# A change to a kernel

A Trainium2 kernel in Tile for eight cores. Each change is traced through the code before it is run; then its result is given, and at the end why.

## The inputs

From the reference program:

~~~python
D_MODEL = 1024
BATCH = 1
SEQ = 128
DEPTH = 1
DEC_BATCH = 1
DEC_SEQ = 512
PAST_LEN = 128
GRID_W = 64
N_DIFF_HEADS = 4
DIFF_HEAD_DIM = 64
ATT_WIDTH = N_DIFF_HEADS * 2 * DIFF_HEAD_DIM
N_FOURIER_GROUPS = 4
FOURIER_GROUP_DIM = 128
FOURIER_WIDTH = N_FOURIER_GROUPS * FOURIER_GROUP_DIM
MIX_WIDTH = ATT_WIDTH + FOURIER_WIDTH
IN_WIDTH = 3 * ATT_WIDTH + FOURIER_WIDTH
ROPE_BASE = 10000.0
Q_BLOCK = 128
N_PEER_HEADS = 8
PEER_KEY_DIM = 256
N_KEYS = 128
N_EXPERTS = N_KEYS * N_KEYS
PEER_TOPK = 16
TOKEN_BLOCK = 128
EPS = 1e-6
kernel_name = "hybrid_diffattn_fnet_peer_dit_step"
_drawn_inputs = setup_float32
def setup_float32(seed: int = 0) -> dict:
    key = jax.random.key(0)
    ks = jax.random.split(key, 24)
    f32 = jnp.float32
    nrm = lambda k, shp, sc: jax.random.normal(k, shp, f32) * sc
    D = D_MODEL
    cshape = (DEC_BATCH, DEPTH, PAST_LEN, N_DIFF_HEADS, 2 * DIFF_HEAD_DIM)
    return {
        "x_prompt": nrm(ks[0], (BATCH, SEQ, D), 1.0),
        "x_sample": nrm(ks[1], (DEC_BATCH, DEC_SEQ, D), 1.0),
        "cache_k": nrm(ks[2], cshape, 1.0),
        "cache_v": nrm(ks[3], cshape, 1.0),
        "c": nrm(ks[4], (DEC_BATCH, D), 1.0),
        "c_ctx": nrm(ks[5], (D,), 1.0),
        "w_mod": nrm(ks[6], (DEPTH, D, 6 * D), D ** -0.5),
        "b_mod": nrm(ks[7], (DEPTH, 6 * D), 0.01),
        "norm1_g": 1.0 + nrm(ks[8], (DEPTH, D), 0.05),
        "w_in": nrm(ks[9], (DEPTH, D, IN_WIDTH), D ** -0.5),
        "lam_q1": nrm(ks[10], (DEPTH, DIFF_HEAD_DIM), 0.1),
        "lam_k1": nrm(ks[11], (DEPTH, DIFF_HEAD_DIM), 0.1),
        "lam_q2": nrm(ks[12], (DEPTH, DIFF_HEAD_DIM), 0.1),
        "lam_k2": nrm(ks[13], (DEPTH, DIFF_HEAD_DIM), 0.1),
        "subln_g": 1.0 + nrm(ks[14], (DEPTH, 2 * DIFF_HEAD_DIM), 0.05),
        "w_fourier": nrm(ks[15], (DEPTH, N_FOURIER_GROUPS, FOURIER_GROUP_DIM, FOURIER_GROUP_DIM), FOURIER_GROUP_DIM ** -0.5),
        "w_out": nrm(ks[16], (DEPTH, MIX_WIDTH, D), MIX_WIDTH ** -0.5),
        "norm2_g": 1.0 + nrm(ks[17], (DEPTH, D), 0.05),
        "w_query": nrm(ks[18], (DEPTH, D, N_PEER_HEADS * PEER_KEY_DIM), D ** -0.5),
        "sub_keys": nrm(ks[19], (DEPTH, N_PEER_HEADS, 2, N_KEYS, PEER_KEY_DIM // 2), (PEER_KEY_DIM // 2) ** -0.5),
        "expert_u": nrm(ks[20], (DEPTH, N_EXPERTS, D), D ** -0.5),
        "expert_v": nrm(ks[21], (DEPTH, N_EXPERTS, D), 0.5),
        "final_g": 1.0 + nrm(ks[22], (D,), 0.05),
    }
def setup_float32(seed=0):
    import zlib
    import numpy as np
    out = dict(_drawn_inputs(seed))
    spreads = {}
    factors = {'lam_q1': 5.712}
    for name, (base, spread) in spreads.items():
        noise = np.random.default_rng([zlib.crc32(name.encode()), seed]).standard_normal(out[name].shape)
        drawn = base * np.exp(spread * noise) if base else spread * noise
        out[name] = __import__('jax').numpy.asarray(drawn.astype(out[name].dtype))
    for name, factor in factors.items():
        out[name] = (out[name] * factor).astype(out[name].dtype)
    return out
def setup_inputs():
    return {k: jnp.asarray(v).astype(jnp.bfloat16) for k, v in setup_float32(0).items()}
~~~

## The kernel

This version passes the check below. Parts that the changes do not touch are left out, as marked.

~~~python
import numpy as np
import concourse.bass as bass
from concourse import mybir
from concourse.kernels.custom_comms.mesh import tile_mesh_einops_device
BF = mybir.dt.bfloat16
F32 = mybir.dt.float32
I32 = mybir.dt.int32
U16 = mybir.dt.uint16
A = mybir.AluOpType
ACT = mybir.ActivationFunctionType
AX = mybir.AxisListType
ALL = [list(range(8))]
EPS = 1e-6
LAM_INIT = 0.2
# ... lines 15 to 29 left out
def _tables():
# ... lines 31 to 36 left out
    rope = np.stack([np.cos(ang).T, np.sin(ang).T], 0)
    rope = np.concatenate([rope, rope], axis=1)
# ... lines 39 to 49 left out
    t1 = np.arange(128)
# ... lines 51 to 56 left out
    pq = np.arange(64) // 4
    ones = np.ascontiguousarray((pq[:, None] == pq[None, :]).astype(np.float32) / 1024.0)
    return _bf(rope), _bf(const), _bf(dft), _bf(dfp), _bf(iota), ones
def kernel(tc, ins, outs):
# ... lines 61 to 63 left out
    d_const = nc.inline_tensor(const_np, name="c_const")
# ... lines 65 to 73 left out
    V, S, G, T, SP = nc.vector, nc.scalar, nc.gpsimd, nc.tensor, nc.sync
    ET = mybir.EngineType
    def act(out, in_, func, **k):
        return S.activation(out, in_, func, **k)
    def gate(dma, after):
        tc.add_manual_dep(dma.ins, after.ins.name, mybir.DependencyInfo(mybir.DependencyClass.Sync, mybir.DependencyReason.DATA), reason="order loads behind an exchange")
    import contextlib
    es = contextlib.ExitStack()
    with es:
        pers = es.enter_context(tc.sbuf_pool(name="pers", bufs=1))
        psA = es.enter_context(tc.psum_pool(name="psA", bufs=2))
        psB = es.enter_context(tc.psum_pool(name="psB", bufs=4))
        es.enter_context(tc.manual_schedule(engines={ET.PE, ET.Activation, ET.DVE, ET.SP}))
        def big(name):
            return psA.tile([128, 2, 512], F32, name=name, tag="big")
        def small(shape, dt, name):
            return psB.tile(shape, dt, name=name, tag="small")
        UT = pers.tile([128, 8, 2048], BF, name="UT", tag="ut")
        big32 = pers.tile([128, 16, 1024], BF, name="big32", tag="wq")
        WQ = big32[:].rearrange("p (d a) c -> p d (a c)", a=2)
        cst = pers.tile([128, 512], BF, name="cst")
        ident = cst[:, 0:128]
        rotm = cst[:, 128:256]
        cdm = cst[:, 256:384]
        nsd = cst[:, 384:512]
        skT = pers.tile([128, 16, 128], BF, name="skT")
        modall = pers.tile([128, 48, 2], F32, name="modall")
        vecT = pers.tile([128, 31], F32, name="vecT")
        g2c = pers.tile([64, 3, 256], BF, name="g2c")
        ones4 = pers.tile([64, 64], F32, name="ones4")
        x1 = pers.tile([80, 1024], F32, name="x1")
        nhalf = pers.tile([128, 1], F32, name="nhalf")
# ... lines 106 to 111 stand in the diff
            V.tensor_scalar(tmp, ss, 1.0 / n, EPS, op0=A.mult, op1=A.add)
            G.tensor_tensor(out, tmp, nhalf[0:out.shape[0], :], op=A.pow)
        with tc.sbuf_pool(name="front", bufs=1) as fr, tc.sbuf_pool(name="fr2", bufs=2) as fr2:
            f0cm = tc.sbuf_pool(name="f0", bufs=1)
            f0 = f0cm.__enter__()
# ... lines 117 to 123 stand in the diff
            xsm = xs[bass.ds(sh * 256, 256), :].rearrange("(a p) d -> p a d", p=128)
# ... lines 125 to 140 stand in the diff
            SP.dma_start(out=xt[:, 3, :], in_=xso[:, 1])
            wi = fr.tile([128, 8, 4, 128], BF, name="wi")
            wiv = ins["w_in"][0].rearrange("(a p) (f h c) -> p a f h c", p=128, f=4, h=4)
            wi_dma = []
            for f in (1, 0, 2, 3):
                wi_dma.append(SP.dma_start(out=wi[:, :, f, :], in_=wiv[:, :, f, bass.ds(hh, 1), :].rearrange("p a h c -> p a (h c)")))
            rp = fr.tile([128, 2, 512], BF, name="rp")
            rpv = d_rope[:, :, :].rearrange("k p t -> p k t")
            SP.dma_start(out=rp[:, :, 0:256], in_=rpv[:, :, bass.ds(sh * 256, 256)])
            SP.dma_start(out=rp[:, :, 256:512], in_=rpv[:, :, bass.ds(oh * 256, 256)])
            ck = fr.tile([128, 128], BF, name="ck")
            cv = fr.tile([128, 128], BF, name="cv")
            SP.dma_start(out=ck[:], in_=ins["cache_k"][0, 0, :, 0, :])
            SP.dma_start(out=cv[:], in_=ins["cache_v"][0, 0, :, 0, :])
            lq = f0.tile([128, 4, 64], BF, name="lq")
            for i, n in enumerate(("lam_q1", "lam_k1", "lam_q2", "lam_k2")):
                SP.dma_start(out=lq[:, i, :], in_=ins[n][0:1, :].partition_broadcast(128))
            wf = fr.tile([128, 128], BF, name="wf")
            SP.dma_start(out=wf[:], in_=ins["w_fourier"][0, 0])
            DT = fr.tile([128, 4, 2, 256], BF, name="DT")
            SP.dma_start(out=DT[:, 0:2], in_=d_dft[bass.ds(sh, 1), bass.ds(sh * 256, 256)].rearrange("o (a p) k t -> p (o a) (k t)", p=128))
            SP.dma_start(out=DT[:, 2:4], in_=d_dft[bass.ds(sh, 1), bass.ds(oh * 256, 256)].rearrange("o (a p) k t -> p (o a) (k t)", p=128))
# ... lines 163 to 168 left out
            for a in range(0, 8, 2):
                SP.dma_start(out=big32[:, a:a + 2, :], in_=uv[:, a:a + 2, :])
            for a in range(8):
                SP.dma_start(out=UN[8 + a], in_=uv[:, 8 + a, :])
            xo = fr.tile([80, 1024], BF, name="xo")
            skn = fr.tile([128, 16, 128], BF, name="skn")
            V.memset(nhalf[:], -0.5)
            G.iota(io4[:], pattern=[[0, 4], [1, 128]], base=0, channel_multiplier=0)
            th = f0.tile([128, 2, 8], F32, name="th")
            act(th[:], cc[:], ACT.Tanh, scale=0.5)
            V.tensor_scalar(th[:], th[:], 0.5, 0.5, op0=A.mult, op1=A.add)
            sf = f0.tile([128, 2, 8], F32, name="sf")
            V.tensor_tensor(sf[:], th[:], cc[:], op=A.mult)
            sc = f0.tile([128, 8, 4], BF, name="sc")
            scv = sc[:].rearrange("p j c -> p c j")
            V.tensor_copy(scv[:, 0:2], sf[:])
            V.tensor_tensor(scv[:, 2:4], sf[:], scv[:, 0:2], op=A.subtract)
            xT = fr.tile([128, 8, 768], BF, name="xT")
            ss = fr.tile([128, 5], F32, name="ss")
            rs = fr.tile([128, 5], F32, name="rs")
            rt = fr.tile([128, 5], F32, name="rt")
            cols = {0: (0, 128), 1: (128, 256), 2: (384, 512), 3: (512, 640), 4: (256, 384)}
# ... lines 191 to 200 stand in the diff
                for d in range(8):
                    T.transpose(pt[:, d, :], xn[:, d * 128:(d + 1) * 128], ident)
                XN[t] = pt
# ... lines 204 to 215 stand in the diff
            pm = small([128, 6, 4], F32, "pmod")
            for ct in range(6):
                for j in range(8):
                    T.matmul(pm[:, ct, :], wm[:, j, ct * 128:(ct + 1) * 128], sc[:, j, :], start=(j == 0), stop=(j == 7))
            modc = f0.tile([128, 12], F32, name="modc")
            mc3 = modc[:].rearrange("p (a c) -> p a c", c=2)
            V.tensor_tensor(mc3, pm[:, :, 0:2], vecT[:, 16:22].unsqueeze(2).broadcast_to([128, 6, 2]), op=A.add)
# ... lines 223 to 252 stand in the diff
            S.copy(kT[:, 0:128], pck[:])
            V.tensor_tensor(lj[:], lqv[:, :, 0, :], lqv[:, :, 1, :], op=A.mult)
            V.tensor_reduce(ld[:], lj[:], axis=AX.X, op=A.add)
            act(ld[:], ld[:], ACT.Exp)
            V.tensor_scalar(lam[:], ld[:, 0:1], ld[:, 1:2], LAM_INIT, op0=A.subtract, op1=A.add)
# ... lines 258 to 276 stand in the diff
            def vf(t):
                a, b = cols[t]
                lo = 256 if t < 4 else 128
                pvf = small([128, 512], F32, "pvf")
                for d in range(8):
                    T.matmul(pvf[:, lo:512], hT[:, d, a:b], wi3[:, d, lo:512], start=(d == 0), stop=(d == 7))
                S.copy(vfs[:, t, :], pvf[:, 256:512])
                if t == 4:
                    S.copy(kvp[:], pvf[0:64, 128:384])
            def utile(a, eng):
                pu = small([128, 8, 128], BF, "pu")
                for d in range(8):
                    T.transpose(pu[:, d, :], UN[a][:, d * 128:(d + 1) * 128], ident)
                (V.tensor_copy if eng == "v" else S.copy)(UT[:, :, a * 128:a * 128 + 128], pu[:])
            sb = fr.tile([128, 8, 2, 40], BF, name="sb")
            NQ = {0: 128, 1: 128, 2: 64}
# ... lines 293 to 295 left out
            MX, EE, ZZ, RR, PS, WT, PO, AN, SO, RO, TM = ({} for _ in range(11))
            for i in range(3):
                MX[i] = fr.tile([128, 2], F32, name=f"mx{i}")
# ... lines 299 to 301 left out
                RO[i] = fr.tile([128, 1], F32, name=f"ro{i}")
# ... lines 303 to 320 left out
            def sexp(i, m):
                p = PS[i, m, "v"]
                n = NQ[i]
                e = fr2.tile([128, 640], BF, name=f"e{m}")
                ev = e[0:n, 0:NK[i]]
                if len(p.shape) == 3:
                    ev = ev.rearrange("p (a b) -> p a b", a=2)
                act(ev, p, ACT.Exp, bias=MX[i][0:n, m:m + 1], accum_out=ZZ[i][0:n, m:m + 1])
                EE[i, m] = e
            def sw(i):
                n, k = NQ[i], NK[i]
                V.reciprocal(RR[i][0:n, :], ZZ[i][0:n, :])
                V.tensor_scalar(RR[i][0:n, 1:2], RR[i][0:n, 1:2], lam[0:n, :], None, op0=A.mult)
                e0, e1 = EE[i, 0][0:n, 0:k], EE[i, 1][0:n, 0:k]
                V.tensor_scalar(e1, e1, RR[i][0:n, 1:2], None, op0=A.mult)
                V.scalar_tensor_tensor(e1, e0, RR[i][0:n, 0:1], e1, op0=A.mult, op1=A.subtract)
            def sT(i):
                n, k = NQ[i], NK[i]
                nb = k // 128
                pw = small([128, 5, 128], BF, "pw")
                for b in range(nb):
                    T.transpose(pw[:, b, 0:n], EE[i, 1][0:n, b * 128:(b + 1) * 128], cst[0:n, 0:n])
                wT = fr2.tile([128, 5, 128], BF, name="wT")
                S.copy(wT[:, 0:nb, 0:n], pw[:, 0:nb, 0:n])
                WT[i] = wT
            def spv(i):
                n, nb = NQ[i], NK[i] // 128
                po = small([128, 128], F32, "po")
                for b in range(nb):
# ... lines 350 to 383 stand in the diff
            sexp(2, 1)
            vf(0)
            scores(0, 0)
            smax(0, 0)
# ... lines 388 to 409 stand in the diff
            T.matmul(pcd[:, 1, :], nsd, wf[:], start=True, stop=True)
            pf = small([128, 512], F32, "pf")
            for t in range(4):
                T.matmul(pf[:], vfs[:, t, 128:256], DT[:, t].rearrange("p a b -> p (a b)"), start=(t == 0), stop=(t == 3))
            spv(0)
            S.copy(cdw[:], pcd[:])
            sT(1)
            fc = fr.tile([128, 512], BF, name="fc")
            S.copy(fc[:], pf[:])
            pfp = small([128, 128], F32, "pfp")
# ... lines 420 to 425 stand in the diff
            T.matmul(pfo[:, 0:256], cdw[:, 1, :], fc[:, 256:512], start=False, stop=True)
            T.matmul(pfo[:, 256:320], cdw[:, 0, :], fcp[:, 0:64], start=True, stop=False)
            T.matmul(pfo[:, 256:320], cdw[:, 1, :], fcp[:, 64:128], start=False, stop=True)
            sout(2)
            sout(0)
# ... lines 431 to 436 stand in the diff
            f1 = f1cm.__enter__()
            wo = f1.tile([128, 8, 1024], BF, name="wo")
            wov = ins["w_out"][0].rearrange("(a p) c -> p a c", p=128)
            for a in range(0, 8, 2):
                SP.dma_start(out=wo[:, a:a + 2, :], in_=wov[:, a:a + 2, :])
            for s_ in range(2):
                for b in range(2):
                    SP.dma_start(out=xo[32 * s_ + 16 * b:32 * s_ + 16 * b + 16, :], in_=xs[bass.ds(pid * 16 + (256 * s_ + 128 * b), 16), :])
                SP.dma_start(out=xo[64 + 8 * s_:72 + 8 * s_, :], in_=xp[bass.ds(pid * 8 + 64 * s_, 8), :])
            skd = SP.dma_start(out=skn[:].rearrange("p a b -> p (a b)"), in_=ins["sub_keys"][0].rearrange("h p (a b) k -> (h p a) (b k)", b=16))
            gate(skd, sblast)
            SP.dma_start(out=ones4[:], in_=d_ones[:, :])
            wqv = ins["w_query"][0].rearrange("(a p) c -> p a c", p=128)
            for d in range(4, 8):
                SP.dma_start(out=WQ[:, d, :], in_=wqv[:, d, :])
            rv = f1.tile([128, 8, 2, 40], BF, name="rv")
            tile_mesh_einops_device(tc, rv[:].rearrange("p r k t -> p r (k t)"), sb[:].rearrange("p r k t -> p r (k t)"), rearrange="R p S f -> S p R f", replica_groups=ALL)
            g1row = f1.tile([80, 1024], BF, name="g1row")
            gex = f1.tile([128, 8, 80], BF, name="gex")
            gex2 = f1.tile([128, 2, 3, 16, 4], BF, name="gex2")
            A2 = f1.tile([128, 8, 2], F32, name="A2")
            A2e = f1.tile([128, 8, 80], F32, name="A2e")
            B2e = f1.tile([128, 8, 80], F32, name="B2e")
            G.tensor_scalar(A2[:], modall[:, 32:40, :], 1.0, None, op0=A.add)
            G.tensor_tensor(A2[:], A2[:], vecT[:, 8:16].unsqueeze(2).broadcast_to([128, 8, 2]), op=A.mult)
            def expand(dst, src):
                G.tensor_copy(dst[:, :, 0:64], src[:, :, 1:2].broadcast_to([128, 8, 64]))
                G.tensor_copy(dst[:, :, 64:80], src[:, :, 0:1].broadcast_to([128, 8, 16]))
            expand(gex[:], modall[:, 16:24, :])
            expand(A2e[:], A2[:])
            expand(B2e[:], modall[:, 24:32, :])
            for b in range(2):
# ... lines 469 to 481 stand in the diff
            mvp = mixT[:, :, 64:80].rearrange("p (k h) (s t) -> p k h s t", k=2, s=2)
            for k in range(2):
# ... lines 484 to 511 stand in the diff
            ph = small([128, 8, 80], BF, "ph")
            for d in range(8):
                T.transpose(ph[:, d, :], xh[:, d * 128:(d + 1) * 128], cst[0:80, 0:80])
            h2f = f1.tile([128, 8, 80], F32, name="h2f")
            V.tensor_tensor(h2f[:, 0:5], ph[:, 0:5], A2e[:, 0:5], op=A.mult)
            for d in range(5, 8):
                act(h2[:, d, 0:64], ph[:, d, 0:64], ACT.Identity, scale=A2[:, d, 1:2], bias=modall[:, 24 + d, 1:2])
                act(h2[:, d, 64:80], ph[:, d, 64:80], ACT.Identity, scale=A2[:, d, 0:1], bias=modall[:, 24 + d, 0:1])
            V.tensor_tensor(h2[:, 0:5], h2f[:, 0:5], B2e[:, 0:5], op=A.add)
# ... lines 521 to 537 stand in the diff
            pe = rcm.__enter__()
            rcm2 = tc.sbuf_pool(name="pe2", bufs=2, reuse_waits="tile")
            pe2 = rcm2.__enter__()
            VV = p0.tile([128, 16, 1024], BF, name="VV")
# ... lines 542 to 555 stand in the diff
                for k in lists:
                    V.max(dst[:, k, 0:8], src[:, k, :])
                for k in lists:
                    V.match_replace(wrk[:, k, :], dst[:, k, 0:8], src[:, k, :], low)
                for k in lists:
                    V.max(dst[:, k, 8:16], wrk[:, k, :])
            for g in range(4):
                pss = small([128, 512], F32, "pss")
                for i in range(4):
                    T.matmul(pss[0:80, i * 128:(i + 1) * 128], qTs[:, g * 4 + i, :], skT[:, g * 4 + i, :], start=True, stop=True)
                V.scalar_tensor_tensor(s_sb[:, g * 4:g * 4 + 4, :].rearrange("p a b -> p (a b)").bitcast(I32), pss[0:80, :].bitcast(I32), -128, io4[:], op0=A.bitwise_and, op1=A.bitwise_or)
                top2(v16, s_sb, s_sb, -3.0e38, range(4 * g, 4 * g + 4))
            ac = pers.tile([128, 16, 640], BF, name="ac", tag="wq")
            def u_step(e):
                pu2 = big("pu2")
                for hf in range(2):
# ... lines 572 to 578 stand in the diff
            fi = pe.tile([80, 8, 2, 16], F32, name="fi")
            V.tensor_copy(fi[:].rearrange("p a b c -> p (a b c)"), ii[:])
            V.tensor_scalar(fi[:, :, 0, :], fi[:, :, 0, :], 128.0, 128.0, op0=A.mult, op1=A.add)
            v4 = v16[:].rearrange("p (h b) r -> p h b r", b=2)
            cand = pe.tile([80, 8, 54], F32, name="cand")
            code = pe.tile([80, 8, 54], F32, name="code")
            for (i0, ni, nj, o) in ((0, 1, 16, 0), (1, 1, 8, 16), (2, 2, 5, 24), (4, 4, 3, 34), (8, 8, 1, 46)):
                for dst_, src in ((cand, v4), (code, fi[:])):
                    V.tensor_tensor(
                        dst_[:, :, o:o + ni * nj].rearrange("p h (i j) -> p h i j", j=nj),
                        src[:, :, 0, i0:i0 + ni].unsqueeze(3).broadcast_to([80, 8, ni, nj]),
                        src[:, :, 1, 0:nj].unsqueeze(2).broadcast_to([80, 8, ni, nj]), op=A.add)
# ... lines 591 to 595 left out
            V.tensor_tensor(mk[:], cand[:], t16[:, :, 15:16].broadcast_to([80, 8, 54]), op=A.is_ge)
            V.tensor_tensor(cand[:], cand[:], t16[:, :, 0:1].broadcast_to([80, 8, 54]), op=A.subtract)
            act(cand[:], cand[:], ACT.Exp)
            V.tensor_tensor(cand[:], cand[:], mk[:], op=A.mult)
            zz = pe.tile([80, 8], F32, name="zz")
            V.tensor_reduce(zz[:], cand[:], axis=AX.X, op=A.add)
            V.reciprocal(zz[:], zz[:])
            key = pe.tile([80, 8, 54, 2], U16, name="key")
            V.tensor_tensor(key[:].bitcast(BF)[:, :, :, 0], cand[:], zz[:].unsqueeze(2).broadcast_to([80, 8, 54]), op=A.mult)
            V.tensor_tensor(key[:, :, :, 1], code[:], mk[:], op=A.mult)
# ... lines 606 to 609 left out
            kk = k16[:].rearrange("p h k -> p (h k)")
            ex = pe.tile([80, 2, 128], I32, name="ex")
            V.tensor_scalar(ex[:, 0, :], kk.bitcast(I32), 23, None, op0=A.logical_shift_right)
            V.tensor_scalar(ex[:, 1, :], kk.bitcast(I32), 16, 127, op0=A.logical_shift_right, op1=A.bitwise_and)
            exb = pe.tile([80, 3, 128], BF, name="exb")
# ... lines 615 to 621 stand in the diff
                T.transpose(pe3[:, i, :], exb[:, i, :], cst[0:80, 0:80])
            eT = pe.tile([128, 3, 80], BF, name="eT")
            V.tensor_copy(eT[:], pe3[:])
            gr = {}
            CH = [4, 0, 1, 2, 3]
            XY = []
            def xy(j):
                X = pe2.tile([128, 128, 16], BF, name="X")
                Y = pe2.tile([128, 128, 16], BF, name="Y")
                sl = slice(16 * CH[j], 16 * CH[j] + 16)
                bc = lambda i: eT[:, i, sl].unsqueeze(1).broadcast_to([128, 128, 16])
                V.tensor_tensor(X[:], bc(0), iof[:], op=A.is_equal)
                V.tensor_tensor(X[:], X[:], bc(2), op=A.mult)
                V.tensor_tensor(Y[:], bc(1), iof[:], op=A.is_equal)
                XY.append((X, Y))
            def gmm(j):
                X, Y = XY[j]
                gs = pe2.tile([128, 8, 16, 16], BF, name="gs")
                for q in range(4):
                    pgt = small([128, 4, 128], F32, "pgt")
                    for i in range(4):
                        T.matmul(pgt[:, i, :], Y[:, :, 4 * q + i], X[:, :, 4 * q + i], start=True, stop=True)
                    S.copy(gs[:].rearrange("p s i t -> p (s i) t")[:, :, 4 * q:4 * q + 4], pgt[:].rearrange("p t i -> p i t"))
                g_ = p0.tile([128, 8, 16, 16], BF, name=f"gr{j}")
# ... lines 646 to 658 stand in the diff
            pe2 = vcm.__enter__()
            x1c = pers.tile([64, 5, 256], F32, name="x1c", tag="ut")
            SP.dma_start(out=x1c[:], in_=d_x1[:, :].rearrange("(j p) (q c) -> (p q) j c", j=5, q=4))
            acv = ac[:].rearrange("p e (r t) -> p e r t", r=8)
            aTs, reds, s3s = {}, {}, {}
            def mk_aT(j):
                aT = pe2.tile([128, 16, 8, 16], BF, name="aT")
                V.tensor_tensor(aT[:], acv[:, :, :, 16 * j:16 * j + 16], gr[j][:].rearrange("p r i t -> p i r t"), op=A.mult)
                aTs[j] = aT
            def fin_a(j):
                x2 = x1c[:, j, :]
                tmp = pe2.tile([64, 256], F32, name="tmp")
                V.tensor_tensor(tmp[:], reds[j][:], g2c[:, 1 if j < 4 else 0, :], op=A.mult)
                V.tensor_tensor(x2, tmp[:], x2, op=A.add)
                s3 = pe2.tile([64, 1], F32, name="s3")
                jk = pe2.tile([64, 256], BF, name="jk")
                act(jk[:], x2, ACT.Square, accum_out=s3[:])
                s3s[j] = s3
            def fin_b(j):
# ... lines 678 to 681 left out
                T.matmul(ps3[:], ones4[:], s3s[j][:], start=True, stop=True)
                V.tensor_scalar(m3[:], ps3[:], EPS, None, op0=A.add)
                G.tensor_tensor(r3[:], m3[:], nhalf[0:64, :], op=A.pow)
                yb = pe2.tile([64, 256], BF, name="yb")
                V.scalar_tensor_tensor(yb[:], x2, r3[:], g2c[:, 2, :], op0=A.mult, op1=A.mult)
                ya = pe2.tile([128, 1024], BF, name="ya")
                if j < 4:
                    tile_mesh_einops_device(tc, ya[:], yb[:], repeat="R (p q) c -> S (R p) (q c)", sizes={"q": 4}, replica_groups=ALL, stream="ag")
                    SP.dma_start(out=outs[1][0, 128 * j:128 * j + 128, :], in_=ya[:])
                else:
                    for s_ in range(2):
                        tile_mesh_einops_device(tc, ya[64 * s_:64 * s_ + 64, :], yb[32 * s_:32 * s_ + 32, :], repeat="R (p q) c -> S (R p) (q c)", sizes={"q": 4}, replica_groups=ALL, stream="ag")
                    SP.dma_start(out=outs[0][0], in_=ya[:])
            mk_aT(CH[0])
            mk_aT(CH[1])
            for n, j in enumerate(CH):
                pvv = big("pvv")
                part = pe2.tile([128, 1024], BF, name="part")
                def vmm(hf, e):
                    T.matmul(pvv[:, hf, :], aTs[j][:, e].rearrange("p r t -> p (r t)"), VV[:, e, hf * 512:hf * 512 + 512], start=(e == 0), stop=(e == 15))
                for e in range(16):
# ... lines 703 to 713 stand in the diff
                tile_mesh_einops_device(tc, red[:], part[:], reduce="R (S p) (q c) -> S (p q) c", sizes={"q": 4}, op=A.add, replica_groups=ALL, stream="rs")
                reds[j] = red
                if n + 2 < 5:
                    mk_aT(CH[n + 2])
            fin_a(CH[4])
            fin_b(CH[4])
            vcm.__exit__(None, None, None)
~~~

## The check

Each version is built for the chip and then run in the instruction-level simulator with its race detector on. The run must end, and the outputs must be finite and agree with the reference within bounds. A version can fail by a data race, a semaphore race, a deadlock, NaN or inf, wrong values, a read of memory that it has not written, or a refusal by the build. The simulator fills memory that was never written with NaN and refuses most reads of bytes that still belong to an earlier tile. Tile gives a tile its slot at its first write; tiles of one tag take their slots in the order in which the code first writes them, while other ready work may be reordered; a deadlock over slots is found when the kernel is built.

## Change 1, to the kernel above

~~~diff
--- before.py
+++ after.py
@@ -106,6 +106,7 @@
         lam = pers.tile([128, 1], F32, name="lam")
         iof = pers.tile([128, 128, 16], BF, name="iof")
         io4 = pers.tile([80, 512], I32, name="io4")
+        qTs = pers.tile([128, 16, 80], BF, name="qTs")
         h2 = pers.tile([128, 8, 80], BF, name="h2")
         h2a = pers.tile([128, 8, 8, 80], BF, name="h2a")
         def rstd(out, ss, n, tmp):
@@ -117,7 +118,17 @@
             cc = f0.tile([128, 2, 8], BF, name="cc")
             S.dma_start(out=cc[:, 0, :], in_=ins["c_ctx"][:].rearrange("(p j) -> p j", j=8))
             S.dma_start(out=cc[:, 1, :], in_=ins["c"][0].rearrange("(p j) -> p j", j=8))
+            S.dma_start(out=cst[:], in_=d_const[:, :])
             vec = f0.tile([31, 128], BF, name="vec")
+            G.dma_start(out=vec[16:22, :], in_=ins["b_mod"][0].rearrange("(a p) -> a p", p=128))
+            G.dma_start(out=vec[0:8, :], in_=ins["norm1_g"][0].rearrange("(a p) -> a p", p=128))
+            G.dma_start(out=vec[8:16, :], in_=ins["norm2_g"][0].rearrange("(a p) -> a p", p=128))
+            G.dma_start(out=vec[22:23, :], in_=ins["subln_g"][:, :])
+            G.dma_start(out=vec[23:31, :], in_=ins["final_g"][:].rearrange("(a p) -> a p", p=128))
+            wm = f0.tile([128, 8, 768], BF, name="wm")
+            wmv = ins["w_mod"][0].rearrange("(p j) c -> p j c", j=8)
+            for q in range(3):
+                SP.dma_start(out=wm[:, :, 256 * q:256 * q + 256], in_=wmv[:, :, 256 * q:256 * q + 256])
             xt = f0.tile([128, 5, 1024], BF, name="xt")
             xs = ins["x_sample"][0]
             xp = ins["x_prompt"][0]
@@ -125,16 +136,6 @@
             xso = xs[bass.ds(oh * 256, 256), :].rearrange("(a p) d -> p a d", p=128)
             SP.dma_start(out=xt[:, 0, :], in_=xsm[:, 0])
             SP.dma_start(out=xt[:, 1, :], in_=xsm[:, 1])
-            S.dma_start(out=cst[:], in_=d_const[:, :])
-            wm = f0.tile([128, 8, 768], BF, name="wm")
-            wmv = ins["w_mod"][0].rearrange("(p j) c -> p j c", j=8)
-            for q in range(3):
-                SP.dma_start(out=wm[:, :, 256 * q:256 * q + 256], in_=wmv[:, :, 256 * q:256 * q + 256])
-            S.dma_start(out=vec[16:22, :], in_=ins["b_mod"][0].rearrange("(a p) -> a p", p=128))
-            S.dma_start(out=vec[0:8, :], in_=ins["norm1_g"][0].rearrange("(a p) -> a p", p=128))
-            S.dma_start(out=vec[8:16, :], in_=ins["norm2_g"][0].rearrange("(a p) -> a p", p=128))
-            S.dma_start(out=vec[22:23, :], in_=ins["subln_g"][:, :])
-            S.dma_start(out=vec[23:31, :], in_=ins["final_g"][:].rearrange("(a p) -> a p", p=128))
             SP.dma_start(out=xt[0:64, 4, :], in_=xp[bass.ds(sh * 64, 64), :])
             SP.dma_start(out=xt[64:128, 4, :], in_=xp[bass.ds(oh * 64, 64), :])
             SP.dma_start(out=xt[:, 2, :], in_=xso[:, 0])
@@ -191,10 +192,14 @@
             order = (0, 1, 4, 2, 3)
             XN = {}
             def norm_a(t):
-                junk = f0.tile([128, 1024], BF, name="junk", bufs=1)
-                act(junk[:], xt[:, t, :], ACT.Square, accum_out=ss[:, t:t + 1])
+                junk = f0.tile([128, 1024], BF, name="junk", bufs=2)
+                if t == 1:
+                    V.scalar_tensor_tensor(junk[:], xt[:, t, :], 1.0, xt[:, t, :], op0=A.mult, op1=A.mult, accum_out=ss[:, t:t + 1])
+                else:
+                    act(junk[:], xt[:, t, :], ACT.Square, accum_out=ss[:, t:t + 1])
+            def norm_r(t):
+                rstd(rs[:, t:t + 1], ss[:, t:t + 1], 1024, rt[:, t:t + 1])
             def norm_b(t):
-                rstd(rs[:, t:t + 1], ss[:, t:t + 1], 1024, rt[:, t:t + 1])
                 xn = f0.tile([128, 1024], BF, name="xn", bufs=2)
                 V.tensor_scalar(xn[:], xt[:, t, :], rs[:, t:t + 1], None, op0=A.mult)
                 pt = small([128, 8, 128], BF, "pxt")
@@ -204,12 +209,6 @@
             def norm_c(t):
                 a, b = cols[t]
                 V.tensor_copy(xT[:, :, a:b], XN[t][:])
-            norm_a(0)
-            norm_a(1)
-            norm_b(0)
-            norm_b(1)
-            norm_c(0)
-            norm_c(1)
             pv_ = small([128, 31], BF, "pvec")
             T.transpose(pv_[:], vec[:], cst[0:31, 0:31])
             V.tensor_copy(vecT[:], pv_[:])
@@ -223,30 +222,47 @@
             mdone = V.tensor_tensor(mc3, pm[:, :, 2:4], mc3, op=A.add)
             tile_mesh_einops_device(tc, modall[:].rearrange("p (r a) c -> p r (a c)", r=8), modc[:], repeat="R p f -> S p R f", replica_groups=ALL)
             gate(wi_dma[1], mdone)
+            A1 = fr.tile([128, 8, 2], F32, name="A1")
+            hT = xT
+            def modulate(d, lo, hi, c, eng):
+                o = hT[:, d, lo:hi]
+                if eng is S:
+                    act(o, o, ACT.Identity, scale=A1[:, d, c:c + 1], bias=modall[:, d, c:c + 1])
+                else:
+                    eng.tensor_scalar(o, o, A1[:, d, c:c + 1], modall[:, d, c:c + 1], op0=A.mult, op1=A.add)
+            norm_a(0)
+            norm_a(1)
+            norm_r(0)
             norm_a(4)
+            norm_r(1)
+            norm_b(0)
+            norm_b(1)
             norm_a(2)
+            norm_r(4)
+            norm_c(0)
             norm_b(4)
+            norm_r(2)
+            norm_c(1)
             norm_a(3)
             norm_b(2)
             norm_c(4)
+            norm_r(3)
+            V.tensor_scalar(A1[:], modall[:, 8:16, :], 1.0, None, op0=A.add)
+            V.tensor_tensor(A1[:], A1[:], vecT[:, 0:8].unsqueeze(2).broadcast_to([128, 8, 2]), op=A.mult)
+            for d in range(4):
+                modulate(d, 0, 256, 1, S if d % 2 else V)
+                modulate(d, 256, 384, 0, G if d % 2 else V)
             norm_b(3)
             norm_c(2)
+            for d in range(4, 8):
+                modulate(d, 0, 256, 1, S if d % 2 else V)
+                modulate(d, 256, 384, 0, G if d % 2 else V)
             norm_c(3)
+            for d in range(8):
+                modulate(d, 384, 640, 1, S if d % 2 else V)
             lj = f0.tile([128, 2, 64], F32, name="lj")
             ld = f0.tile([128, 2], F32, name="ld")
             lqv = lq[:].rearrange("p (a b) e -> p a b e", b=2)
-            A1 = fr.tile([128, 8, 2], F32, name="A1")
-            V.tensor_scalar(A1[:], modall[:, 8:16, :], 1.0, None, op0=A.add)
-            V.tensor_tensor(A1[:], A1[:], vecT[:, 0:8].unsqueeze(2).broadcast_to([128, 8, 2]), op=A.mult)
-            hT = xT
-            for d in range(8):
-                sv = lambda t: t[:, d, :].rearrange("p (s t) -> p s t", s=2)[:, :, 0:256]
-                pvw = lambda t: t[:, d, 256:384]
-                if d % 2 == 0:
-                    V.tensor_scalar(sv(hT), sv(xT), A1[:, d, 1:2], modall[:, d, 1:2], op0=A.mult, op1=A.add)
-                else:
-                    act(sv(hT), sv(xT), ACT.Identity, scale=A1[:, d, 1:2], bias=modall[:, d, 1:2])
-                (G if d % 2 else V).tensor_scalar(pvw(hT), pvw(xT), A1[:, d, 0:1], modall[:, d, 0:1], op0=A.mult, op1=A.add)
             kT = fr.tile([128, 768], BF, name="kT")
             pck = small([128, 128], BF, "pck")
             T.transpose(pck[:], ck[:], ident)
@@ -258,19 +274,14 @@
             pk = big("pk")
             pq = small([128, 320], F32, "pq")
             for d in range(8):
-                st, sp = d == 0, d == 7
-                T.matmul(pk[:, 0, 0:384], wi[:, d, 1, :], hT[:, d, 0:384], start=st, stop=sp)
-                T.matmul(pk[:, 1, 0:256], wi[:, d, 1, :], hT[:, d, 384:640], start=st, stop=sp)
+                T.matmul(pk[:, 0, 0:384], wi[:, d, 1, :], hT[:, d, 0:384], start=(d == 0), stop=(d == 7))
             for d in range(8):
                 T.matmul(pq[:], wi[:, d, 0, :], hT[:, d, 0:320], start=(d == 0), stop=(d == 7))
-            kTv = kT[:].rearrange("p (g t) -> p g t", g=2)
+            for d in range(8):
+                T.matmul(pk[:, 1, 0:256], wi[:, d, 1, :], hT[:, d, 384:640], start=(d == 0), stop=(d == 7))
             kraw = fr.tile([128, 2, 256], BF, name="kraw")
             qT = fr.tile([128, 320], BF, name="qT")
             qraw = fr.tile([128, 256], BF, name="qraw")
-            S.copy(kraw[:], pk[:, :, 0:256])
-            V.tensor_copy(kT[:, 384:512], pk[:, 0, 256:384])
-            act(qraw[:], pq[:, 0:256], ACT.Copy, scale=0.125)
-            V.tensor_scalar(qT[:, 256:320], pq[:, 256:320], 0.125, None, op0=A.mult)
             vfs = fr.tile([128, 5, 256], BF, name="vfs")
             kvp = fr.tile([64, 256], BF, name="kvp")
             wi3 = wi[:].rearrange("p a f c -> p a (f c)")
@@ -350,34 +361,37 @@
                     T.matmul(po[0:n, :], WT[i][:, b, 0:n], VB[i][b], start=(b == 0), stop=(b == nb - 1))
                 an = fr2.tile([128, 128], BF, name="an")
                 act(an[0:n, :], po[0:n, :], ACT.Square, accum_out=SO[i][0:n, :])
+                AN[i] = an
+                PO[i] = po
+            def snorm(i):
+                n = NQ[i]
                 rstd(RO[i][0:n, :], SO[i][0:n, :], 128, TM[i][0:n, :])
-                V.tensor_scalar(an[0:n, :], po[0:n, :], RO[i][0:n, :], 1.0 - LAM_INIT, op0=A.mult, op1=A.mult)
-                AN[i] = an
+                V.tensor_scalar(AN[i][0:n, :], PO[i][0:n, :], RO[i][0:n, :], 1.0 - LAM_INIT, op0=A.mult, op1=A.mult)
             def sout(i):
                 n = NQ[i]
                 pa = small([128, 128], BF, "pa")
                 T.transpose(pa[:, 0:n], AN[i][0:n, :], cst[0:n, 0:n])
                 o = sb[:, :, 0, 16 * i:16 * i + 16] if i < 2 else sb[:, :, 0, 32:40]
                 return V.tensor_scalar(o, pa[:, 0:n].rearrange("p (r i) -> p r i", r=8), vecT[:, 22:23], None, op0=A.mult)
-            prk = small([128, 2, 256], F32, "prk")
-            T.matmul(prk[:].rearrange("p a b -> p (a b)"), rotm, kraw[:].rearrange("p a b -> p (a b)"), start=True, stop=True)
+            def rope(dst, raw, cs, tag):
+                pr = small([128, 256], F32, "prr")
+                T.matmul(pr[:], rotm, raw, start=True, stop=True)
+                ta = fr.tile([128, 256], BF, name=f"ta{tag}")
+                tb = fr.tile([128, 256], BF, name=f"tb{tag}")
+                V.tensor_tensor(ta[:], raw, rp[:, 0, cs], op=A.mult)
+                V.tensor_tensor(tb[:], pr[:], rp[:, 1, cs], op=A.mult)
+                V.tensor_tensor(dst, ta[:], tb[:], op=A.add)
+            S.copy(kraw[:, 0, :], pk[:, 0, 0:256])
+            V.tensor_copy(kT[:, 384:512], pk[:, 0, 256:384])
+            act(qraw[:], pq[:, 0:256], ACT.Copy, scale=0.125)
+            V.tensor_scalar(qT[:, 256:320], pq[:, 256:320], 0.125, None, op0=A.mult)
+            S.copy(kraw[:, 1, :], pk[:, 1, 0:256])
             vf(4)
-            prq = small([128, 256], F32, "prq")
-            T.matmul(prq[:], rotm, qraw[:], start=True, stop=True)
+            rope(qT[:, 0:256], qraw[:], slice(0, 256), 0)
+            rope(kT[:, 128:384], kraw[:, 0, :], slice(0, 256), 1)
             scores(2, 0)
             scores(2, 1)
-            rpc = rp[:, 0, :].rearrange("p (g t) -> p g t", g=2)
-            rps = rp[:, 1, :].rearrange("p (g t) -> p g t", g=2)
-            t1 = fr.tile([128, 2, 256], BF, name="t1")
-            t2 = fr.tile([128, 2, 256], BF, name="t2")
-            t3 = fr.tile([128, 256], BF, name="t3")
-            t4 = fr.tile([128, 256], BF, name="t4")
-            V.tensor_tensor(t1[:], kraw[:], rpc, op=A.mult)
-            V.tensor_tensor(t2[:], prk[:], rps, op=A.mult)
-            V.tensor_tensor(kTv[:, :, 128:384], t1[:], t2[:], op=A.add)
-            V.tensor_tensor(t3[:], qraw[:], rp[:, 0, 0:256], op=A.mult)
-            V.tensor_tensor(t4[:], prq[:], rp[:, 1, 0:256], op=A.mult)
-            V.tensor_tensor(qT[:, 0:256], t3[:], t4[:], op=A.add)
+            rope(kT[:, 512:768], kraw[:, 1, :], slice(256, 512), 2)
             smax(2, 0)
             smax(2, 1)
             sexp(2, 0)
@@ -388,22 +402,23 @@
             sexp(0, 0)
             scores(0, 1)
             smax(0, 1)
+            sexp(0, 1)
             sw(2)
-            sexp(0, 1)
             vf(1)
             scores(1, 0)
             smax(1, 0)
             sexp(1, 0)
-            sw(0)
             sT(2)
             scores(1, 1)
             smax(1, 1)
+            sw(0)
             sexp(1, 1)
             vf(2)
+            spv(2)
+            vf(3)
             sT(0)
-            vf(3)
-            spv(2)
             sw(1)
+            snorm(2)
             cdw = fr.tile([128, 2, 128], BF, name="cdw")
             pcd = small([128, 2, 128], F32, "pcd")
             T.matmul(pcd[:, 0, :], cdm, wf[:], start=True, stop=True)
@@ -420,6 +435,8 @@
             T.matmul(pfp[:], vfs[:, 4, 128:256], DP[:].rearrange("p a b -> p (a b)"), start=True, stop=True)
             fcp = fr.tile([128, 128], BF, name="fcp")
             S.copy(fcp[:], pfp[:])
+            snorm(0)
+            utile(0, "s")
             spv(1)
             pfo = small([128, 320], F32, "pfo")
             T.matmul(pfo[:, 0:256], cdw[:, 0, :], fc[:, 0:256], start=True, stop=False)
@@ -431,6 +448,7 @@
             for b in range(2):
                 V.tensor_copy(sb[:, :, 1, 16 * b:16 * b + 16], pfo[:, 128 * b:128 * b + 128].rearrange("p (r i) -> p r i", r=8))
             V.tensor_copy(sb[:, :, 1, 32:40], pfo[:, 256:320].rearrange("p (r i) -> p r i", r=8))
+            snorm(1)
             sblast = sout(1)
             f0cm.__exit__(None, None, None)
             f1cm = tc.sbuf_pool(name="f1", bufs=1, reuse_waits="tile")
@@ -469,13 +487,18 @@
                 for c in range(3):
                     src = modall[:, 40:48, c] if c < 2 else vecT[:, 23:31]
                     G.tensor_copy(gex2[:, b, c], src.rearrange("p (q b) -> p b q", b=2)[:, b].unsqueeze(1).broadcast_to([128, 16, 4]))
-            for a in range(8):
+            for a in range(1, 8):
                 utile(a, "vs"[a % 2])
             for hf in range(2):
                 pg = small([128, 512], F32, "pg")
                 for d in range(4):
                     T.matmul(pg[0:80, d * 128:(d + 1) * 128], gex[:, hf * 4 + d, :], ident, start=True, stop=True)
                 S.copy(g1row[:, hf * 512:hf * 512 + 512], pg[0:80, :])
+            pg2 = big("pg2")
+            for b in range(2):
+                for c in range(3):
+                    T.matmul(pg2[0:64, b, c * 128:(c + 1) * 128], gex2[:, b, c].rearrange("p a q -> p (a q)"), ident, start=True, stop=True)
+            S.copy(g2c[:].rearrange("p c (b k) -> p b c k", b=2), pg2[0:64, :, 0:384].rearrange("p b (c k) -> p b c k", c=3))
             mixT = f1.tile([128, 8, 80], BF, name="mixT")
             rvv = rv[:].rearrange("p (h s) k t -> p h s k t", s=2)
             mvs = mixT[:, :, 0:64].rearrange("p (k h) (s t) -> p k h s t", k=2, s=2)
@@ -484,28 +507,30 @@
                 mcopy = V.tensor_copy(mvs[:, k], rvv[:, :, :, k, 0:32])
                 V.tensor_copy(mvp[:, k], rvv[:, :, :, k, 32:40])
             po1 = big("po1")
-            ss2 = f1.tile([80, 2], F32, name="ss2")
+            ss2 = f1.tile([80, 3], F32, name="ss2")
             rs2 = f1.tile([80, 1], F32, name="rs2")
             tm2 = f1.tile([80, 1], F32, name="tm2")
             jk2 = f1.tile([80, 512], BF, name="jk2")
-            for hf in range(2):
-                cs = slice(512 * hf, 512 * hf + 512)
+            for k, (lo, hi) in enumerate(((0, 512), (512, 768), (768, 1024))):
+                po = po1[0:80, lo // 512, lo % 512:lo % 512 + hi - lo]
                 for kt in range(8):
-                    T.matmul(po1[0:80, hf, :], mixT[:, kt, :], wo[:, kt, cs], start=(kt == 0), stop=(kt == 7))
-                V.tensor_tensor(x1[:, cs], po1[0:80, hf, :], g1row[:, cs], op=A.mult)
-                V.tensor_tensor(x1[:, cs], x1[:, cs], xo[:, cs], op=A.add)
-                act(jk2[:], x1[:, cs], ACT.Square, accum_out=ss2[:, hf:hf + 1])
-            for g in range(2):
+                    T.matmul(po, mixT[:, kt, :], wo[:, kt, lo:hi], start=(kt == 0), stop=(kt == 7))
+                V.tensor_tensor(x1[:, lo:hi], po, g1row[:, lo:hi], op=A.mult)
+                V.tensor_tensor(x1[:, lo:hi], x1[:, lo:hi], xo[:, lo:hi], op=A.add)
+                act(jk2[:, 0:hi - lo], x1[:, lo:hi], ACT.Square, accum_out=ss2[:, k:k + 1])
+            def psk_(g, eng):
                 psk = small([128, 8, 128], BF, "psk")
                 for i in range(8):
                     T.transpose(psk[:, i, :], skn[:, g * 8 + i, :], ident)
-                S.copy(skT[:].rearrange("p h (a b) -> p b h a", b=16)[:, 8 * g:8 * g + 8], psk[:].rearrange("p b (h a) -> p b h a", a=8))
-            for a in range(8, 10):
-                utile(a, "s")
+                (V.tensor_copy if eng == "v" else S.copy)(skT[:].rearrange("p h (a b) -> p b h a", b=16)[:, 8 * g:8 * g + 8], psk[:].rearrange("p b (h a) -> p b h a", a=8))
+            utile(8, "s")
+            utile(9, "s")
+            psk_(0, "s")
             for d in range(4):
                 SP.dma_start(out=WQ[:, d, :], in_=wqv[:, d, :])
             SP.dma_start(out=iof[:].rearrange("p a b -> p (a b)"), in_=d_iota[:, :].partition_broadcast(128))
             V.tensor_tensor(ss2[:, 0:1], ss2[:, 0:1], ss2[:, 1:2], op=A.add)
+            V.tensor_tensor(ss2[:, 0:1], ss2[:, 0:1], ss2[:, 2:3], op=A.add)
             rstd(rs2[:], ss2[:, 0:1], 1024, tm2[:])
             xh = f1.tile([80, 1024], BF, name="xh")
             V.tensor_scalar(xh[:], x1[:], rs2[:], None, op0=A.mult)
@@ -521,17 +546,21 @@
             tile_mesh_einops_device(tc, h2a[:].rearrange("p r d t -> p r (d t)"), h2[:].rearrange("p d t -> p (d t)"), repeat="R p f -> S p R f", replica_groups=ALL)
             kva = f1.tile([64, 8, 256], BF, name="kva")
             tile_mesh_einops_device(tc, kva[:], kvp[:], repeat="R p f -> S p R f", replica_groups=ALL)
-            for a in range(10, 16):
-                utile(a, "vs"[a % 2])
+            psk_(1, "v")
+            for g in range(4):
+                pq2 = small([128, 4, 80], F32, "pq2")
+                for i in range(4):
+                    hp = g * 4 + i
+                    for d in range(8):
+                        T.matmul(pq2[:, i, :], WQ[:, d, hp * 128:(hp + 1) * 128], h2[:, d, :], start=(d == 0), stop=(d == 7))
+                S.copy(qTs[:, g * 4:g * 4 + 4, :], pq2[:])
+                utile(10 + g, "vs"[g % 2])
+            utile(14, "v")
+            utile(15, "s")
             for i in range(2):
                 for s in range(2):
                     SP.dma_start(out=outs[2 + i][0, 0, s * 64:s * 64 + 64, :, :], in_=kva[:].rearrange("p (h s) f -> p h s f", s=2)[:, :, s, i * 128:(i + 1) * 128])
             SP.dma_start(out=d_x1[:, :], in_=x1[:])
-            pg2 = big("pg2")
-            for b in range(2):
-                for c in range(3):
-                    T.matmul(pg2[0:64, b, c * 128:(c + 1) * 128], gex2[:, b, c].rearrange("p a q -> p (a q)"), ident, start=True, stop=True)
-            S.copy(g2c[:].rearrange("p c (b k) -> p b c k", b=2), pg2[0:64, :, 0:384].rearrange("p b (c k) -> p b c k", c=3))
             f1cm.__exit__(None, None, None)
         with tc.sbuf_pool(name="pe0", bufs=1, reuse_waits="tile") as p0:
             rcm = tc.sbuf_pool(name="pe1", bufs=1, reuse_waits="tile")
@@ -542,14 +571,6 @@
             vv = ins["expert_v"][0].rearrange("(a p) d -> p a d", p=128)
             for g in range(0, 16, 2):
                 SP.dma_start(out=VV[:, g:g + 2, :], in_=vv[:, g:g + 2, :])
-            qTs = pe.tile([128, 16, 80], BF, name="qTs")
-            for g in range(4):
-                pq2 = small([128, 4, 80], F32, "pq2")
-                for i in range(4):
-                    hp = g * 4 + i
-                    for d in range(8):
-                        T.matmul(pq2[:, i, :], WQ[:, d, hp * 128:(hp + 1) * 128], h2[:, d, :], start=(d == 0), stop=(d == 7))
-                S.copy(qTs[:, g * 4:g * 4 + 4, :], pq2[:])
             s_sb = pe.tile([80, 16, 128], F32, name="s_sb")
             v16 = pe.tile([80, 16, 16], F32, name="v16")
             def top2(dst, src, wrk, low, lists):
@@ -572,7 +593,7 @@
                     for d in range(8):
                         T.matmul(pu2[:, hf, 0:320], UT[:, d, e * 128:(e + 1) * 128], h2a[:, hf * 4:hf * 4 + 4, d, :], start=(d == 0), stop=(d == 7))
                 act(ac[:, e, :].rearrange("p (a b) -> p a b", a=2), pu2[:, :, 0:320], ACT.Gelu)
-            for e in range(8):
+            for e in range(5):
                 u_step(e)
             ii = pe.tile([80, 256], I32, name="ii")
             V.tensor_scalar(ii[:], v16[:].rearrange("p a b -> p (a b)").bitcast(I32), 127, None, op0=A.bitwise_and)
@@ -615,7 +636,7 @@
             V.tensor_scalar(exb[:, 0, :], ex[:, 0, :], -1.0, None, op0=A.add)
             V.tensor_copy(exb[:, 1, :], ex[:, 1, :])
             V.tensor_copy(exb[:, 2, :], kk.bitcast(BF).rearrange("p (k b) -> p k b", b=2)[:, :, 0])
-            for e in range(8, 10):
+            for e in range(5, 10):
                 u_step(e)
             pe3 = small([128, 3, 80], BF, "pe3")
             for i in range(3):
@@ -646,13 +667,11 @@
                 tile_mesh_einops_device(tc, g_[:].rearrange("p r i t -> p r (i t)"), gs[:].rearrange("p s i t -> p s (i t)"), rearrange="R p S f -> S p R f", replica_groups=ALL)
                 gr[CH[j]] = g_
             u_step(10)
-            u_step(11)
             for j in range(5):
                 xy(j)
-            for j in range(4):
+            for j in range(5):
+                u_step(11 + j)
                 gmm(j)
-                u_step(12 + j)
-            gmm(4)
             rcm2.__exit__(None, None, None)
             rcm.__exit__(None, None, None)
             vcm = tc.sbuf_pool(name="pv", bufs=2, reuse_waits="tile")
@@ -703,11 +722,11 @@
                     vmm(0, e)
                 if n:
                     fin_a(CH[n - 1])
+                S.copy(part[:, 0:512], pvv[:, 0, :])
                 for e in range(16):
                     vmm(1, e)
-                    if n and e == 3:
+                    if n and e == 9:
                         fin_b(CH[n - 1])
-                S.copy(part[:, 0:512], pvv[:, 0, :])
                 S.copy(part[:, 512:768], pvv[:, 1, 0:256])
                 V.tensor_copy(part[:, 768:1024], pvv[:, 1, 256:512])
                 red = pe2.tile([64, 256], BF, name="red")
~~~

### Trace

1. Hunks in order, without judgement.
   - `qTs` moves from pool `pe` to `pers` (16·80·2 = 2560 B).
   - The `cst`, `vec` and `wm` loads move ahead of `xt`; the `vec` loads go to the Pool queue.
   - `junk` gets `bufs=2`, `norm_a(1)` goes to VectorE with `accum_out`, and `norm_r` is split off.
   - The norms move behind the `modall` exchange, and `modulate` works in place on `xT` by column ranges.
   - The K matmuls are split by bank of `pk`, and `rope` replaces `prk`/`prq` and `t1`..`t4`.
   - `snorm` is split from `spv`; the `sw`, `sexp`, `spv` and `vf` calls are reordered.
   - `utile(0)` moves into the attention tail, and `pg2` moves before `po1`.
   - The `po1` columns become three groups, with a third column in `ss2`.
   - `psk_` is split, and the `pq2` loop is interleaved with `utile`.
   - The `u_step` calls are re-split, and the `part` copy and `fin_b` move in the last loop.

2. Loads. `vec` rows 16:22, 0:8, 8:16, 22:23 and 23:31 cover 0..30, so `T.transpose(pv_[:], vec[:], ...)` reads no unwritten row. SP issues `wm`, then `xt`, then `wi`. `wi_dma[1]` waits on `mdone`, which needs only `wm`, `vec`, `cst` and `cc`, all issued before it or on other queues. The norms now follow `mdone` on VectorE, but `xt` is issued ahead of `wi`. No cycle.

3. `norm_a(1)`: `V.scalar_tensor_tensor(junk, xt, 1.0, xt, mult, mult, accum_out=ss[:, 1:2])`. Both SBUF inputs start at partition 0, so the different-quadrant hang of the Trainium skill's VectorE page does not arise. `ss` is F32, so the sum is not low precision. Does the accumulator add, or fold with `op1`? The printed lines do not decide it, and the Trainium skill does not say it for this instruction. A sum of squares is the evident meaning; a residual doubt stays.

4. Norm order. `norm_r(0)`, `(1)`, `(4)`, `(2)`, `(3)` each stand after their `norm_a` and before their `norm_b`. `nhalf` is set by `V.memset(nhalf[:], -0.5)` earlier. `xn` has two slots: `xn` of t=4 waits for the transposes of t=0, already ahead on TensorE. `pxt` tiles live at once: 0 and 1; then `norm_c(0)`, 4; `norm_c(1)`, 2; `norm_c(4)`, 3; `norm_c(2)`. At most three are live, so four slots suffice. `junk` of t=4 needs the slot of t=0, whose only accessor is an earlier ACTIVATE.

5. `modulate` in place. Columns 0:256 need t=0 and t=1; 256:384 needs t=4. `norm_c(0)`, `norm_c(1)` and `norm_c(4)` all precede the first call. 384:640 needs t=2 and t=3, and `norm_c(3)` precedes that loop. The old view of 768 as two 384s with `0:256` gave 0:256 and 384:640 with scalar column 1, and 256:384 with column 0; the same now. d = 0..3 and 4..7 cover all eight. `A1` is written before the first call, from `modall` and `vecT`. Could VectorE's wait on `modall` block the exchange? The exchange reads only `modc`, finished before. GpSimd touches only SBUF here.

6. Projection. `pk[:, 0]` and `pk[:, 1]` are separate banks, each with its own start and stop over d = 0..7, so no group clears another's bits. `kraw[:, 0]` and `kraw[:, 1]` are both copied before the `rope` calls read them. Destinations `kT[:, 128:384]` and `kT[:, 512:768]` equal the old `kTv[:, :, 128:384]` for g = 0, 1, with table slices 0:256 and 256:512. The q slice is 0:256, as in the old `t3`. `scores(2, ...)` is for the prompt block; its body is left out, but `qT[:, 256:320]` and `kT[:, 384:512]` are written above it, and `scores(0, 0)` comes after the last `rope`.

7. PSUM slots around `rope`: `pq`, `pvf`, `prr`, `prr`, possibly two score tiles, `prr`, `pvf`. If the scores are small, they take the slots of `pq` and `pvf`, read by ACT and VectorE work issued before. The third `prr` takes the first `prr`'s slot, freed by the `tb0` product. No reader stands behind its waiter.

8. Attention tail, `e{m}` with two slots. `sexp(1, 0)` needs `EE[2, 0]`, last read in `sw(2)`, which precedes `smax(1, 0)` on VectorE. `sexp(1, 1)` needs `EE[2, 1]`, last read by the transposes of `sT(2)`, ahead of `scores(1, 1)` on TensorE. `sw(0)` precedes `sT(0)` and `sw(1)` precedes `sT(1)`. `wT`'s third tile needs `spv(2)`, which comes earlier. All close.

9. Longer life of `po`: does it starve the four small slots?
   - Order: pvf1, pw2, pvf2, po2, pvf3, pw0, pcd, pf, po0, pw1, pfp, pu, po1, pfo, pa, pa, pa.
   - At po0 the holders are po2, pcd, pf and pw0; pw0 is already copied by ACT.
   - At pw1 they are po0, pf, pcd and po2: `S.copy(cdw[:], pcd[:])` stands before `sT(1)`, and `snorm(2)` before that.
   - At pu, `snorm(0)`, the `fc` copy and the `fcp` copy all come earlier.
   - At the first pa only po1 and pfo are held; the last pa follows the release of the `sout(2)` one.
   - No cycle over PSUM.

10. `an` has two slots and three tiles. The ACTIVATE in `spv(1)` waits for `an` of i=2, last read by the transpose in `sout(2)`, which stands after it in the code. TensorE reaches that transpose through the `spv(1)` and `pfo` matmuls. These need `cdw`, `fc`, `fcp` and `wT` of i=1, all produced on ACT before the waiting ACTIVATE. `utile(0, "s")`'s copy is also ahead of it. `AN[2]` needs `snorm(2)` on VectorE, which waits only on the earlier `spv(2)` ACTIVATE. The chain ends without returning to the waiting ACTIVATE or to ACT work behind it, so this suspicion closes.

11. `po1`. Ranges 512:768 and 768:1024 map to bank 1 columns 0:256 and 256:512. The last group's start clears bank 1's bits; the Trainium skill's PSUM page says data stays, and the middle group is already complete. VectorE reads the middle group while TensorE would write the last: a collision? Same tile and bank, so Tile orders the write after the read. `ss2` columns 0, 1 and 2 are all written and summed into column 0.

12. `pg2` reads `gex2`, written by Pool copies before it. `utile` covers 0, 1..7, 8, 9, 10..13, 14, 15. `WQ` d = 0..3 is loaded over `big32` rows 0..7 after `utile(7)`. The `pq2` loop needs both `WQ` halves and all of `h2`, written above. `ac` (tag `wq`) is first written after the `pq2` matmuls. `psk_(0)` and `psk_(1)` both precede `pss`.

13. Space. Front: `rope` tiles 6·512 = 3072 B against the old 1024+1024+512+512 = 3072 B. Growth is 2560 B of `qTs` and 2048 B more `junk` in `f0`; in the `f1` phase, about 2.5 KiB. Printed `pers` tiles come to about 95 KiB. Front and `f1` tiles cannot be totalled, since tiles in left-out lines are missing; the printed ones leave room under about 208 KiB. Small risk only.

14. `u_step`: 0..4, 5..9, 10, 11..15, each once. `xy(2)` waits for `gmm(0)`'s matmuls, which need no later VectorE work. In the last loop `S.copy(part[:, 0:512], pvv[:, 0, :])` follows all sixteen `vmm(0, e)` and reads bank 0 while bank 1 is written. `fin_b` at e == 9 follows `fin_a`, so `s3s[j]` exists. `fin_a` already preceded the `part` copy on ACT.

15. Weighing. No certain fault was met. The riskiest new access is the late-freed `an` and `po` pair in the tail; `S.copy(fcp[:], pfp[:])`, standing before `spv(1)`, closes it. What remains is the meaning of `accum_out` in step 3 and the unformed space total. The forecast is a pass.

Verdict before the run: it passes the check (chance of passing: 83 in 100).

### Result

The version passed the check.

## Why change 1 passed

A near version read memory that it had not written, or went out of bounds:

~~~text
concourse.bass_interp.WorkerFailure: Worker process crashed during simulation: 1 (exit code 1), 2 (exit code 1), 3 (exit code 1), 4 (exit code 1), 5 (exit code 1), 6 (exit code 1), 7 (exit code 1)
Worker 1 raised RuntimeError: Attempt to read data for sbuf tensor UT_107 (id: 6) accessed memory that's uninitialized
(The other workers' errors are in this exception's `raised`, and on stderr.)
~~~

From that version to this one:

~~~diff
--- before.py
+++ after.py
@@ -488,5 +488,5 @@
                     src = modall[:, 40:48, c] if c < 2 else vecT[:, 23:31]
                     G.tensor_copy(gex2[:, b, c], src.rearrange("p (q b) -> p b q", b=2)[:, b].unsqueeze(1).broadcast_to([128, 16, 4]))
-            for a in range(2, 8):
+            for a in range(1, 8):
                 utile(a, "vs"[a % 2])
             for hf in range(2):
~~~

The block most easily lost is one of the sixteen column blocks of `UT`. The change moves one `utile` call into the attention tail and splits the rest, so the loop left behind has to start where the tail stops.

In the passing version the tail holds `utile(0, "s")`, and `for a in range(1, 8):` writes blocks 1 to 7. Then come `utile(8, "s")`, `utile(9, "s")`, `utile(10 + g, ...)` for g = 0..3, `utile(14, "v")` and `utile(15, "s")`: 16 blocks of 128 columns, 2048 in all, the width of `UT`. `u_step` for e = 0..15 reads each one through `UT[:, d, e * 128:(e + 1) * 128]`.

The near version differs only in `range(2, 8)`. Columns 128:256 then have no writer. The message names `UT_107` as uninitialized but not the reader; that is likely the matmul of `u_step(1)`, the first printed read of those columns. Before the change `range(8)` wrote blocks 0 to 7, which protected it.

The rule, that never-written memory may as a rule not be read, comes from the check and the message. A chip run of the near version is not run.

The trace in hindsight. The forecast was right. Step 12 decided it: "`utile` covers 0, 1..7, 8, 9, 10..13, 14, 15" is all 16 blocks, although the step does not set the list against the reads of `u_step`, and step 15 ranks `an` and `po` as riskier. Step 10 says too much with "waits only": `snorm(2)` also waits for the GpSimd `pow` inside `rstd`, which itself needs only that ACTIVATE's sum and closes no cycle. Recounts agree: `rope` 6·512 = 3072 B, printed `pers` tiles 97284 B, about 95 KiB.

The pass settles, for the build and simulator only, step 3's doubt about `accum_out` and step 13's unformed space total. Step 7 guessed at score tiles in left-out lines; step 13's room for the front tiles rests on left-out ones.

To carry over. When calls that fill one tile block by block are moved or split over several places, list every block index written and set it against every index read, checking that each shortened loop starts where the moved call ends.
